# A change to a kernel

A Trainium2 kernel in raw Bass. Each change is traced through the code before it is run; then its result is given, and at the end why.

## The inputs

From the reference program:

~~~python
D_MODEL = 2048
BATCH = 1
SEQ = 256
DEPTH = 2
N_MIXERS = 2
N_ATTN_LAYERS = (DEPTH + 1) // 2
N_CONV_LAYERS = DEPTH // 2
HEAD_DIM = 128
N_HEADS = D_MODEL // HEAD_DIM
N_KV_HEADS = 4
N_REP = N_HEADS // N_KV_HEADS
IDX_HEADS = 16
IDX_DIM = 64
TOPK_MAX = 256
Q_BLOCK = 128
CONV_WIDTH = 3
FFN_HIDDEN = int(math.ceil(8 * D_MODEL / 3 / 256) * 256)
ROPE_THETA = 10000.0
RMS_EPS = 1e-6
Q_COLS = N_HEADS * HEAD_DIM
KV_COLS = N_KV_HEADS * HEAD_DIM
QI_COLS = IDX_HEADS * IDX_DIM
ATTN_IN_COLS = Q_COLS + 2 * KV_COLS + QI_COLS + IDX_DIM + IDX_HEADS
ATTN_SPLITS = (Q_COLS, Q_COLS + KV_COLS, Q_COLS + 2 * KV_COLS,
               Q_COLS + 2 * KV_COLS + QI_COLS, Q_COLS + 2 * KV_COLS + QI_COLS + IDX_DIM)
kernel_name = "hybrid_dsa_shortconv_swiglu"
_drawn_inputs = setup_inputs
def setup_inputs(seed: int = 0) -> dict:
    key = jax.random.key(seed)
    ks = jax.random.split(key, 16)
    f32 = jnp.float32
    def w(k, shape, fan_in):
        return jax.random.normal(k, shape, f32) * (fan_in ** -0.5)
    def gain(k, shape):
        return 1.0 + 0.02 * jax.random.normal(k, shape, f32)
    na, nc = N_ATTN_LAYERS, N_CONV_LAYERS
    return {
        "x": jax.random.normal(ks[0], (BATCH, SEQ, D_MODEL), f32),
        "attn_norm": gain(ks[1], (na, D_MODEL)),
        "attn_w_in": w(ks[2], (na, D_MODEL, ATTN_IN_COLS), D_MODEL),
        "attn_q_norm": gain(ks[3], (na, HEAD_DIM)),
        "attn_k_norm": gain(ks[4], (na, HEAD_DIM)),
        "attn_w_out": w(ks[5], (na, N_HEADS * HEAD_DIM, D_MODEL), N_HEADS * HEAD_DIM),
        "conv_norm": gain(ks[6], (nc, D_MODEL)),
        "conv_w_in": w(ks[7], (nc, D_MODEL, 3 * D_MODEL), D_MODEL),
        "conv_w": w(ks[8], (nc, CONV_WIDTH, D_MODEL), CONV_WIDTH),
        "conv_w_out": w(ks[9], (nc, D_MODEL, D_MODEL), D_MODEL),
        "ffn_norm": gain(ks[10], (DEPTH, D_MODEL)),
        "ffn_w_gate": w(ks[11], (DEPTH, D_MODEL, FFN_HIDDEN), D_MODEL),
        "ffn_w_up": w(ks[12], (DEPTH, D_MODEL, FFN_HIDDEN), D_MODEL),
        "ffn_w_down": w(ks[13], (DEPTH, FFN_HIDDEN, D_MODEL), FFN_HIDDEN),
    }
def setup_inputs(seed=0):
    import zlib
    import numpy as np
    out = dict(_drawn_inputs(seed))
    spreads = {}
    factors = {'attn_q_norm': 8.0, 'attn_k_norm': 8.0, 'conv_norm': 2.828, 'ffn_norm': 3.277}
    for name, (base, spread) in spreads.items():
        noise = np.random.default_rng([zlib.crc32(name.encode()), seed]).standard_normal(out[name].shape)
        drawn = base * np.exp(spread * noise) if base else spread * noise
        out[name] = jnp.asarray(drawn.astype(out[name].dtype))
    for name, factor in factors.items():
        out[name] = (out[name] * factor).astype(out[name].dtype)
    return out
~~~

## The kernel

This version passes the check below. Parts that the changes do not touch are left out, as marked.

~~~python
from contextlib import ExitStack
import numpy as np
import concourse.bass as bass
from concourse import mybir
from concourse.alu_op_type import AluOpType as ALU
ACT = mybir.ActivationFunctionType
F32 = mybir.dt.float32
F32R = mybir.dt.float32r
AX_X = mybir.AxisListType.X
P = 128
TOK = 256
D = 2048
KT = D // P
HEADS, KV, REP, HD = 16, 4, 4, 128
IH, ID = 16, 64
F = 5632
FT = F // P
TOPK = 64
EPS = 1e-6
RING = 4
SLOT = 1024
WIDE, NARROW = 512, 256
# ... lines 23 to 29 left out
S_AO = S_QKV + KV * 12
# ... lines 31 to 33 left out
S_CO = S_CV + 8 * 12
S_GU1 = S_CO + 4 * 8
S_DN1 = S_GU1 + (FT // 4) * 16
S_END = S_DN1 + 4 * 22
def trunk(nc, x, attn_w_in, attn_w_out, conv_w_in, conv_w_out, w_gate, w_up, w_down,
          gains, head_gains, conv_taps, tables, mats, bounds, out):
    with ExitStack() as ctx:
        def sb(name, shape, dt=F32, stack=ctx):
            return stack.enter_context(nc.sbuf_tensor(name, shape, dt))
        def sem(name):
            return ctx.enter_context(nc.semaphore(name))
        stage = sb("stage", [P, RING, SLOT])
        w_hi = sb("w_hi", [P, RING, SLOT], F32R)
        w_lo = sb("w_lo", [P, RING, SLOT], F32R)
        xs = sb("xs", [P, KT, 2 * TOK], F32R)
        res = sb("res", [P, KT, TOK])
# ... lines 50 to 53 left out
        cross = sb("cross", [P, 4, TOK])
        total = sb("total", [P, 4, TOK])
# ... lines 56 to 94 left out
        hs = sb("hs", [P, FT, 2 * TOK], F32R, stack=whole)
        whole.close()
        rows = [buf[:, :, :].rearrange("p (a b) t -> p a (b t)", a=2) for buf in (square, sums, gated, cross)]
# ... lines 98 to 102 left out
        ps = ctx.enter_context(nc.psum_tensor("ps", [P, 8, 512], F32))
        COS_H, SIN_H, COS_I, SIN_I = (tab[:, i, :] for i in range(4))
        ps_heads = ps[:, 4:7, :].rearrange("p b c -> p (b c)")
        IDENT, MEAN_D = (mat[:, i, :] for i in range(2))
        MEAN_H, ROT_H, ROT_I, DUP, DUP_ROT = (mat_a[:, i, :] for i in range(5))
# ... lines 108 to 111 left out
        loaded = [sem(f"loaded{i}") for i in range(RING)]
        v_loaded = [sem(f"v_loaded{i}") for i in range(RING)]
        hi_done = sem("hi_done")
        lo_done = sem("lo_done")
        slot_used = sem("slot_used")
# ... lines 117 to 120 left out
        res_added = sem("res_added")
# ... lines 122 to 185 left out
        gate_summed = sem("gate_summed")
# ... lines 187 to 189 left out
        up_summed = sem("up_summed")
        up_scaled = sem("up_scaled")
        hidden_done = sem("hidden_done")
        hidden_hi = sem("hidden_hi")
        hidden_ready = sem("hidden_ready")
        cv_cross = sem("cv_cross")
        cv_summed = sem("cv_summed")
        cv_scaled = sem("cv_scaled")
        zeros_set = sem("zeros_set")
        z_ready = sem("z_ready")
        tap_step = sem("tap_step")
        y_done = sem("y_done")
        y_hi = sem("y_hi")
# ... lines 203 to 212 stand in the diff
        def per_tile(ap, width):
            return ap.unsqueeze(2).to_broadcast([P, ap.shape[1], width])
        index_scores = prob[:, :].rearrange("p (h c) -> p h c", h=4)
        def chunk(a, h):
            return slice(P * h, P * (h + 1)) if a == 0 else slice(512 + TOK * h, 512 + TOK * (h + 1))
        def heads(ap, a):
            return (ap[:, 0:512] if a == 0 else ap[:, 512:1536]).rearrange("p (h c) -> p h c", h=4)
        def merged(*steps):
            out = {}
            for part_steps in steps:
                for at, some in part_steps.items():
                    out[at] = out.get(at, []) + some
            return out
        X_BANKS = (2, 6)
# ... lines 227 to 229 left out
        X_GAINED = (gated, total)
# ... lines 231 to 233 left out
        def _(sp):
            def load(n, pos, rows_of, width):
                k = rows_of.shape[0] // P
                if not isinstance(n, int) or n >= RING:
                    sp.wait_ge(lo_done, n - (RING - 1))
                dst = stage[:, pos, 0:k * width].rearrange("p (k n) -> p k n", k=k)
                sp.dma_start(dst, rows_of.rearrange("(k p) n -> p k n", p=P)).then_inc(loaded[pos], 16)
            def load_block(n, w, base, col, width, tiles):
                per = SLOT // width if width >= NARROW else 4
                for s in range(tiles // per):
                    load(n + s, s % RING, w[s * per * P:(s + 1) * per * P, base:][:, bass.ds(col, width)], width)
            def load_x(j):
                sp.dma_start(xin[:, :, WIDE * j:WIDE * (j + 1)],
                             x[:, WIDE * j:WIDE * (j + 1)].rearrange("(a p) n -> p a n", p=P)).then_inc(in_x[j], 16)
            sp.dma_start(mat.ap(), mats[:, 0:2, :]).then_inc(in_ident, 16)
# ... lines 249 to 251 left out
            for c in range(4):
                rows_of = w_in[c * WIDE:(c + 1) * WIDE, D + 2 * KV * HD:]
                load(S_KI + 2 * c, 2 * c % RING, rows_of[:, IH * ID:IH * ID + ID + IH], ID + IH)
                load(S_KI + 2 * c + 1, (2 * c + 1) % RING, rows_of[:, 0:NARROW], NARROW)
                if c < 2:
                    load_x(c + 2)
            with sp.Fori(1, 4) as i:
                load_block(S_QI + 4 * i, w_in, D + 2 * KV * HD, NARROW * i, NARROW, KT)
            with sp.Fori(0, KV) as g:
                n = S_QKV + 12 * g
                for s in range(4):
                    rows4 = slice(s * 4 * P, (s + 1) * 4 * P)
                    sp.wait_ge(lo_done, n + s - (RING - 1))
                    dst = stage[:, s, :].rearrange("p (k n) -> p k n", k=4)
                    for side, arrived in ((0, loaded[s]), (1, v_loaded[s])):
                        src = w_in[rows4, D + side * KV * HD:][:, bass.ds(HD * g, HD)]
                        sp.dma_start(dst[:, :, side * HD:(side + 1) * HD],
                                     src.rearrange("(k p) n -> p k n", p=P)).then_inc(arrived, 16)
                load_block(n + 4, w_in, 0, WIDE * g, NARROW, KT)
                load_block(n + 8, w_in, NARROW, WIDE * g, NARROW, KT)
            def load_wide(first, w, tiles):
                slots = tiles // 2
                with sp.Fori(0, 2) as i:
                    for u in range(2):
                        for s in range(slots):
                            load(first + 2 * slots * i + u * slots + s, (u * slots + s) % RING,
                                 w[s * 2 * P:(s + 1) * 2 * P, WIDE * u:][:, bass.ds(2 * WIDE * i, WIDE)], WIDE)
            def load_ffn(first, layer):
                with sp.Fori(0, FT // 4) as i:
                    load_block(first + 16 * i, w_gate[layer], 0, WIDE * i, WIDE, KT)
                    load_block(first + 16 * i + 8, w_up[layer], 0, WIDE * i, WIDE, KT)
            load_wide(S_AO, attn_w_out, KT)
            load_ffn(S_GU0, 0)
            load_wide(S_DN0, w_down[0], FT)
            with sp.Fori(0, 8) as i:
                for u, base in enumerate((D, 2 * D, 0)):
                    col = NARROW * i if u < 2 else (P * i) * 2
                    load_block(S_CV + 12 * i + 4 * u, conv_w_in, base, col, NARROW, KT)
# ... lines 290 to 304 stand in the diff
            def stream(n, banks, width, tiles, moving, ready=None, count=P, place=0, after=None,
                       only=None, every=1):
                per = SLOT // width if width >= NARROW else 4
                step = width if width >= NARROW else count
                for s in only or range(tiles // per):
                    pe.wait_ge(lo_done, n + every * s + 1)
                    for kk in range(per):
                        k = s * per + kk
                        if ready is not None:
                            ready(k)
                        rhs = moving(k)
                        for m in range((width + P - 1) // P):
                            at = slice(kk * step + m * P, kk * step + m * P + count)
                            bank = ps[0:count, banks[m], :]
                            slot = (place + every * s) % RING
                            full = (bank, w_hi[:, slot, at], rhs)
                            low = (bank[:, TOK:], w_lo[:, slot, at], rhs[:, 0:TOK])
                            last = k == tiles - 1
                            if last:
                                pe.matmul(*low, start=False, stop=False)
                                mm = pe.matmul(*full, start=False, stop=True)
                            else:
                                pe.matmul(*full, start=k == 0, stop=False)
                                mm = pe.matmul(*low, start=False, stop=False)
                    mm.then_inc(slot_used, 1)
                    for other in (after or {}).get(s, ()):
                        other()
            low_banks, high_banks = (0, 1, 2, 3), (4, 5, 6, 7)
            def xs_tile(k):
                return xs[:, k, :]
            def hs_tile(k):
                return hs[:, k, :]
            def xs_wait(stage_no):
                def ready(k):
                    if k % 4 == 0:
                        pe.wait_ge(xs_ready, 4 * stage_no + k // 4 + 1)
                return ready
# ... lines 342 to 345 left out
            def turn_x(j):
                pe.wait_ge(in_x[j], 16)
                if j >= 2:
                    pe.wait_ge(res_added, j - 1)
                for m in range(4):
                    for a in range(2):
                        at = TOK * (m % 2) + P * a
                        mm = pe.transpose(ps[:, X_BANKS[j % 2] + m // 2, at:at + P],
                                          xin[:, a, (4 * j + m) * P:(4 * j + m + 1) * P], IDENT)
                mm.then_inc(x_turned, 1)
            def ki_turn():
# ... lines 357 to 360 left out
                for a in range(2):
                    mm = pe.transpose(ps[:, 5, a * P:a * P + 80], kiwi[0:80, a * P:(a + 1) * P], IDENT[0:80, 0:80])
                mm.then_inc(ki_turned, 1)
            def qi_turn(i):
# ... lines 365 to 369 left out
                for m in range(2):
                    mm = pe.matmul(ps[:, 7, m * TOK:(m + 1) * TOK], ROT_I, total[:, m, :], start=True, stop=True)
                mm.then_inc(qi_turned, 1)
            def score_heads(i):
# ... lines 374 to 377 left out
                for h in range(4):
                    half = slice(ID * (h % 2), ID * (h % 2) + ID)
                    for a, (c0, c1) in enumerate(COLS):
                        mm = pe.matmul(ps[:, 4 + h, c0:c1], qir[half, h // 2, a * P:(a + 1) * P],
                                       kir[half, 0:c1 - c0], start=True, stop=True)
                mm.then_inc(score_made, 1)
            for j in range(3):
                turn_x(j)
            for c in range(4):
                stream(S_KI, (4,), ID + IH, KT, xs_tile, xs_wait(0), count=ID + IH, only=(c,), every=2)
# ... lines 388 to 390 left out
            pe.wait_ge(res_added, 4)
            stream(S_QI + 4, (2, 3), NARROW, KT, xs_tile,
                   after={0: [lambda: stat(0)], 2: [lambda: qi_turn(0)], 3: [ki_turn]})
            pe.wait_ge(qi_summed, 2)
            stream(S_QI + 8, (0, 1), NARROW, KT, xs_tile,
                   after={1: [lambda: score_heads(0)], 2: [lambda: qi_turn(1)]})
            pe.wait_ge(qi_summed, 3)
            stream(S_QI + 12, (2, 3), NARROW, KT, xs_tile,
                   after={0: [lambda: score_heads(1)], 2: [lambda: qi_turn(2)]})
            def turn_kvq(g):
# ... lines 401 to 404 left out
                for a in range(2):
                    mm = pe.transpose(ps[:, 5, a * P:(a + 1) * P], raw[:, 1, a * P:(a + 1) * P], IDENT)
                mm.then_inc(v_made, 1)
                pe.wait_ge(q_gained, 2 * g + 1)
                for m in range(2):
                    mm = pe.matmul(ps[:, 6, m * TOK:(m + 1) * TOK], ROT_H, gated[:, m, :], start=True, stop=True)
                mm.then_inc(q_turned, 1)
            def turn_q23(p):
                pe.wait_ge(q_gained, 2 * p + 2)
                for m in range(2):
                    mm = pe.matmul(ps[:, 7, m * TOK:(m + 1) * TOK], ROT_H, gated[:, 2 + m, :], start=True, stop=True)
                mm.then_inc(q_turned, 1)
            def vars_q(p):
                pe.wait_ge(q_squared, 2 * p + 2)
                pe.wait_ge(v_ready, p + 1)
                for a in range(2):
                    for h in range(REP):
                        mm = pe.matmul(ps[:, 5, 4 * a + h:4 * a + h + 1], square[:, h, a * P:(a + 1) * P],
                                       MEAN_H[:, 0:1], start=True, stop=True)
                mm.then_inc(q_var, 1)
            def logits(p):
# ... lines 426 to 428 left out
                for a, (c0, c1) in enumerate(COLS):
                    for h in range(REP):
                        mm = pe.matmul(ps_heads[:, chunk(a, h)], qr[:, h, a * P:(a + 1) * P], kr[:, 0:c1 - c0],
                                       start=True, stop=True)
                    mm.then_inc(s_made, 1)
            def turn_prob(p):
                for a, blocks in enumerate((range(4), range(4, 12))):
                    pe.wait_ge(prob_ready, 2 * p + a + 1)
                    for c in blocks:
                        mm = pe.transpose(ps_heads[:, c * P:(c + 1) * P], prob[:, c * P:(c + 1) * P], IDENT)
                    mm.then_inc(pt_made, 1)
# ... lines 440 to 473 left out
            last = KV - 1
            for j in range(4):
# ... lines 476 to 479 left out
                else:
                    pe.wait_ge(res_added, 3 + j)
                stream(S_AO + 8 * j, (low_banks, high_banks)[j % 2], WIDE, KT, hs_tile, None if j else ao_ready,
                       after=None if j else {0: [lambda: turn_q23(last), lambda: vars_q(last)],
                                             1: [lambda: logits(last)],
                                             4: [lambda: turn_prob(last), lambda: outputs(last)]})
            def project(first, q, tiles, waits, ready=None):
                slots = tiles // 2
                with pe.Fori(0, 2) as i:
                    for u in range(2):
                        waits(u)
                        pe.wait_ge(res_added, 4 * q + 2 * i + u - 1)
                        stream(first + 2 * slots * i + slots * u, (low_banks, high_banks)[u], WIDE, tiles,
                               hs_tile, ready, place=slots * u % RING)
            def ffn(layer, first, q):
                def body(i, first_time):
# ... lines 496 to 498 left out
                    else:
                        pe.wait_ge(gate_summed, fb)
                    stream(first + 16 * i, low_banks, WIDE, KT, xs_tile, xs_wait(q) if first_time else None,
                           after={6: [lambda: stat(q)]} if first_time else None)
                    if first_time:
                        pe.wait_ge(stat_root, q + 1)
                    else:
                        pe.wait_ge(up_summed, fb)
                    stream(first + 16 * i + 8, high_banks, WIDE, KT, xs_tile)
                body(0, True)
                with pe.Fori(1, FT // 4) as i:
                    body(i, False)
            def down(layer, first, q):
                blocks = (FT // 4) * (layer + 1)
                def waits(u):
                    pe.wait_ge(up_summed if u else gate_summed, blocks)
                def ready(k):
                    if k in (0, FT - 4):
                        pe.wait_ge(hidden_ready, blocks if k else blocks - 1)
                project(first, q, FT, waits, ready)
            ffn(0, S_GU0, 1)
            down(0, S_DN0, 2)
            def conv(i, first_time):
# ... lines 522 to 526 left out
                stream(n, (0, 1), NARROW, KT, xs_tile, xs_wait(2) if first_time else None)
                if not first_time:
                    pe.wait_ge(cv_summed, 3 * i - 1)
                stream(n + 4, (2, 3), NARROW, KT, xs_tile)
                if first_time:
                    stat(2)
                else:
                    pe.wait_ge(cv_summed, 3 * i)
                stream(n + 8, (4, 5), NARROW, KT, xs_tile)
            conv(0, True)
            with pe.Fori(1, 8) as i:
                conv(i, False)
            def co_waits(u):
                pe.wait_ge(cv_summed, 23 + u)
            def y_wait(k):
                if k in (0, KT - 2):
# ... lines 543 to 572 stand in the diff
                for j in range(at, at + slots):
                    n = first + per_loop * i + j
                    act.wait_ge(loaded[j % RING], 16 * ((first + j) // RING + 1) + 16 * (per_loop // RING) * i)
                    if first + j >= RING:
                        act.wait_ge(slot_used, n - (RING - 1))
                    nc.scalar.activation(w_hi[:, j % RING, :], stage[:, j % RING, :], ACT.Copy).then_inc(hi_done, 1)
            def take_cross(banks, dst, n_done, sem_out, count=P):
                act.wait_ge(slot_used, n_done)
                b0, b1 = banks
                nc.scalar.activation(dst, ps[0:count, b0:b1, TOK:], ACT.Copy).then_inc(sem_out, 1)
            def stat(no):
                act.wait_ge(stat_made, no + 1)
                act.wait_ge(const_set, 2)
                nc.scalar.activation(rms[:, :], ps[:, 7, 0:TOK], ACT.Sqrt, bias=eps[:, 0:1]).then_inc(stat_root, 1)
            def res_square(rb):
                act.wait_ge(res_added, rb + 1)
# ... lines 589 to 591 left out
                nc.scalar.activation(square[:, :, :], res[:, j4:j4 + 4, :], ACT.Square).then_inc(res_squared, 1)
            def res_high(rb):
                act.wait_ge(res_gained, rb + 1)
                j4 = 4 * (rb % 4)
                nc.scalar.activation(xs[:, j4:j4 + 4, 0:TOK], gated[:, :, :], ACT.Copy).then_inc(res_hi, 1)
            def steps_between(first, slots, steps, per_loop=0, i=0, at=0):
                for j in range(slots):
                    split(first, 1, per_loop, i, at + j)
                    for step in steps.get(j, ()):
                        step()
            act.dma_start(gain.ap(), gains).then_inc(in_gain, 16)
            def x_copy(j):
                act.wait_ge(x_turned, j + 1)
                b = X_BANKS[j % 2]
                nc.scalar.activation(res[:, 4 * j:4 * j + 4, :].rearrange("p m t -> p (m t)"),
                                     ps[:, b:b + 2, :].rearrange("p b c -> p (b c)"), ACT.Copy).then_inc(res_added, 1)
            x_copy(0)
            for j in range(4):
# ... lines 610 to 612 left out
                nc.scalar.activation(xs[:, 4 * j:4 * j + 4, 0:TOK], X_GAINED[j % 2][:, :, :],
                                     ACT.Copy).then_inc(res_hi, 1)
                for n in (2 * j, 2 * j + 1):
                    act.wait_ge(loaded[n % RING], 16 * (n // RING + 1))
                    if n >= RING:
                        act.wait_ge(slot_used, n - (RING - 1))
                    w = START_WIDTHS[n % 2]
                    nc.scalar.activation(w_hi[:, n % RING, 0:w], stage[:, n % RING, 0:w], ACT.Copy).then_inc(hi_done, 1)
# ... lines 621 to 625 left out
            def ki_halves():
                act.wait_ge(slot_used, 7)
                nc.scalar.activation(cross[0:80, 0, :], ps[0:80, 4, TOK:], ACT.Copy).then_inc(ki_cross, 1)
            def weights_of_heads():
                act.wait_ge(ki_turned, 1)
                nc.scalar.activation(wt[:, :, :], ps[:, 5, 0:TOK].rearrange("p (a c) -> p a c", a=2)[:, :, ID:ID + IH],
                                     ACT.Copy, scale=IH ** -0.5 * ID ** -0.5).then_inc(wt_ready, 1)
# ... lines 633 to 645 left out
            def gain_k(g):
# ... lines 647 to 653 left out
                nc.scalar.activation(k_gn[:, :], raw[:, 0, :], ACT.Copy, scale=hgain[:, 1:2]).then_inc(k_gained, 1)
# ... lines 655 to 668 left out
            def values(p):
                act.wait_ge(v_made, p + 1)
                nc.scalar.activation(vt[:, :, :], ps[:, 5, 0:TOK].rearrange("p (a c) -> p a c", a=2),
                                     ACT.Copy).then_inc(v_ready, 1)
# ... lines 673 to 683 left out
            def copy_pt(p):
                for a, (c0, c1) in enumerate(((0, 512), (512, 1536))):
                    act.wait_ge(pt_made, 2 * p + a + 1)
                    nc.scalar.activation(pt[:, c0:c1], ps_heads[:, c0:c1], ACT.Copy).then_inc(pt_copied, 1)
            def out_high(p):
                for a in range(2):
                    act.wait_ge(o_made, 2 * p + a + 1)
                    nc.scalar.activation(hs[:, bass.ds(4 * p, 4), a * P:(a + 1) * P],
                                         ps[:, 4 + a, :].rearrange("p (h q) -> p h q", h=4), ACT.Copy).then_inc(o_hi, 1)
# ... lines 693 to 695 left out
            def head_steps(p, at):
                steps = ([lambda: qkv_halves(p, 2)], [lambda: root_k(p), lambda: gain_q(p, 1), lambda: values(p)],
# ... lines 698 to 714 left out
            low_banks, high_banks = (0, 4), (4, 8)
            def res_steps(rb, n_done, last=False):
                def halves():
                    act.wait_ge(res_added, rb)
                    take_cross((low_banks, high_banks)[rb % 2], cross[:, :, :], n_done, res_cross)
                if last:
                    return {3: [halves]}
                if rb % 4 == 3:
                    return {3: [halves], 4: [lambda: res_high(rb), lambda: res_square(rb)]}
                return {3: [halves], 4: [lambda: res_square(rb)], 5: [lambda: res_high(rb)]}
            def project(first, q, tiles, before):
                slots = tiles // 2
                for j in range(4):
                    steps_between(first, slots, before, at=slots * j)
                    before = res_steps(4 * q + j, first + slots * (j + 1), last=q == 4)
                return before
            def hidden_tiles(fb):
                return hs[:, bass.ds(4 * fb, 4), 0:TOK]
            def gate_steps(fb, done, n_done):
                def halves():
                    if done or not isinstance(fb, int) or fb:
                        act.wait_ge(up_summed, fb + done)
                    take_cross(low_banks, cross[:, :, :], n_done, gate_cross)
                def silu():
                    act.wait_ge(gate_scaled, fb + done + 1)
                    nc.scalar.activation(gated[:, :, :], gated[:, :, :], ACT.Silu).then_inc(gate_silu, 1)
                return {11: [halves], 12: [silu]}
            def up_steps(fb, done, n_done):
                def halves():
                    act.wait_ge(gate_summed, fb + done + 1)
                    take_cross(high_banks, cross[:, :, :], n_done, up_cross)
                def high():
                    act.wait_ge(hidden_done, fb + done + 1)
                    nc.scalar.activation(hidden_tiles(fb), total[:, :, :], ACT.Copy).then_inc(hidden_hi, 1)
                return {3: [halves], 4: [high]}
            def ffn(layer, first, q, before):
                done = FT // 4 * layer
                steps_between(first, 16, before | {10: [lambda: stat(q)]} | gate_steps(0, done, first + 8))
                with act.Fori(1, FT // 4) as i:
                    steps = up_steps(i - 1, done, first + 16 * i) | gate_steps(i, done, first + 16 * i + 8)
                    steps_between(first, 16, steps, 16, i)
                return up_steps(FT // 4 - 1, done, first + 16 * (FT // 4))
            def conv_steps(i, u, n_done):
                def halves():
                    if isinstance(i, int) and i == 0 and u == 0:
                        act.wait_ge(res_added, 12)
                    else:
                        act.wait_ge(cv_summed, 3 * i + u)
                    take_cross((2 * u, 2 * u + 2), cross[:, 0:2, :], n_done, cv_cross)
                def high():
                    act.wait_ge(y_done, i + 1)
                    nc.scalar.activation(hs[:, bass.ds(2 * i, 2), 0:TOK], total[:, 0:2, :], ACT.Copy).then_inc(y_hi, 1)
                return {(7, 11, 3)[u]: [halves]} | ({4: [high]} if u == 2 else {})
            def conv(before):
                steps_between(S_CV, 12, before | conv_steps(0, 0, S_CV + 4) | {10: [lambda: stat(2)]}
                              | conv_steps(0, 1, S_CV + 8))
                with act.Fori(1, 8) as i:
                    n = S_CV + 12 * i
                    steps_between(S_CV, 12, conv_steps(i - 1, 2, n) | conv_steps(i, 0, n + 4)
                                  | conv_steps(i, 1, n + 8), 12, i)
                return conv_steps(7, 2, S_CO)
            before = project(S_AO, 1, KT, last_head_steps)
            before = ffn(0, S_GU0, 1, before)
            before = project(S_DN0, 2, FT, before)
            before = conv(before)
            before = project(S_CO, 3, KT, before)
# ... lines 781 to 798 stand in the diff
            def split(first, slots, per_loop=0, i=0, at=0):
                for j in range(at, at + slots):
                    n = first + per_loop * i + j
                    dve.wait_ge(hi_done, n + 1)
                    p = j % RING
                    tt(w_lo[:, p, :], stage[:, p, :], f32(w_hi[:, p, :]), ALU.subtract).then_inc(lo_done, 1)
            def steps_between(first, slots, steps, per_loop=0, i=0, at=0):
                for j in range(slots):
                    split(first, 1, per_loop, i, at + j)
                    for step in steps.get(j, ()):
                        step()
            def stat_sum_step(no):
                dve.wait_ge(sums_done, 4 * no + 4)
                nc.vector.tensor_reduce(colsum[:, :], sums[:, :, :].rearrange("p m t -> p t m"), AX_X,
                                        ALU.add).then_inc(stat_sum, 1)
# ... lines 814 to 816 left out
            def res_gain(rb):
                dve.wait_ge(res_added, rb + 1)
                q, j = divmod(rb, 4)
                tt(gated[:, :, :], res[:, 4 * j:4 * j + 4, :], per_tile(gain[:, q, 4 * j:4 * j + 4], TOK),
# ... lines 821 to 826 left out
            def res_sums(rb):
                dve.wait_ge(res_squared, rb + 1)
                if rb % 4:
                    dve.wait_ge(sums_done, rb)
                    tt(sums[:, :, :], sums[:, :, :], square[:, :, :], ALU.add).then_inc(sums_done, 1)
                else:
                    nc.vector.tensor_copy(sums[:, :, :], square[:, :, :]).then_inc(sums_done, 1)
            def res_steps(rb):
                q, j = divmod(rb, 4)
                bank = 4 * (rb % 2)
                def add():
                    dve.wait_ge(res_cross, rb - 3)
                    tt(total[:, :, :], ps[:, bank:bank + 4, 0:TOK], cross[:, :, :], ALU.add).then_inc(res_summed, 1)
                    dve.wait_ge(res_summed, rb - 3)
                    now = res[:, 4 * j:4 * j + 4, :]
                    tt(now, now, total[:, :, :], ALU.add).then_inc(res_added, 1)
                if q == 4:
                    return {3: [add]}
                steps = {3: [add], 4: [lambda: res_gain(rb)], 5: [lambda: res_low(rb)],
                         6: [lambda: res_sums(rb)]}
                if j == 3:
                    return {3: [add, lambda: res_gain(rb)], 4: [lambda: res_low(rb)],
                            5: [lambda: res_sums(rb), lambda: stat_sum_step(q)]}
                return steps
            def project(first, q, tiles, before):
                slots = tiles // 2
                for j in range(4):
                    steps_between(first, slots, before, at=slots * j)
                    before = res_steps(4 * q + j)
                return before
            def x_gain(j):
                dve.wait_ge(res_added, j + 1)
# ... lines 859 to 864 left out
            for j in range(4):
# ... lines 866 to 870 left out
                for n in (2 * j, 2 * j + 1):
                    dve.wait_ge(hi_done, n + 1)
                    p, w = n % RING, START_WIDTHS[n % 2]
                    tt(w_lo[:, p, 0:w], stage[:, p, 0:w], f32(w_hi[:, p, 0:w]), ALU.subtract).then_inc(lo_done, 1)
            dve.wait_ge(in_small, 80)
            def ki_sum():
                dve.wait_ge(ki_cross, 1)
                tt(kiwi[0:80, :], ps[0:80, 4, 0:TOK], cross[0:80, 0, :], ALU.add).then_inc(qi_summed, 1)
# ... lines 879 to 882 left out
            def ki_rope():
# ... lines 884 to 888 left out
                tt(kir[:, :], kir[:, :], k_sq[:, :], ALU.add).then_inc(ki_ready, 1)
                nc.vector.memset(score[:, :], 0.0).then_inc(score_step, 1)
            def qi_sum(i):
# ... lines 892 to 896 left out
                tt(two, ps[:, b0:b1, 0:TOK], cross[:, 0:2, :], ALU.add).then_inc(qi_summed, 1)
# ... lines 898 to 901 left out
            def qi_rope(i):
# ... lines 903 to 909 left out
                tt(qir[:, :, :], gated[:, 0:2, :], square[:, 0:2, :], ALU.add).then_inc(qi_ready, 1)
            def add_scores(i):
                dve.wait_ge(wt_ready, 1)
                dve.wait_ge(rel_done, i + 1)
                for h in range(4):
                    for a, (c0, c1) in enumerate(COLS):
                        dve.wait_ge(score_step, 8 * i + max(1, 2 * h + a))
                        nc.vector.scalar_tensor_tensor(score[:, c0:c1], index_scores[:, h, c0:c1],
                                                       wt[:, a, 4 * i + h:4 * i + h + 1], score[:, c0:c1],
                                                       ALU.mult, ALU.add).then_inc(score_step, 1)
# ... lines 920 to 933 left out
            def make_mask():
# ... lines 935 to 938 left out
                nc.vector.tensor_scalar(mask[:, :], mask[:, :], DROP, None, ALU.add).then_inc(top_step, 1)
                top(TOPK // 2 + 3)
                tt(mask[:, :], mask[:, :], bound[:, 1, :], ALU.min).then_inc(mask_ready, 1)
            def qkv_sum(g, u):
# ... lines 943 to 951 left out
                tt(two, ps[:, b0:b1, 0:TOK], cross[:, 0:2, :], ALU.add).then_inc(qkv_summed, 1)
                dve.wait_ge(qkv_summed, 3 * g + u + 1)
                tt(two, two, bcast(rstd[:, :], 2), ALU.mult).then_inc(qkv_scaled, 1)
            def rope_k(p):
# ... lines 956 to 960 left out
                tt(kr[:, :], kr[:, :], k_sq[:, :], ALU.add).then_inc(k_roped, 1)
# ... lines 962 to 968 left out
            def rope_q(p):
                dve.wait_ge(q_cos, p + 1)
                dve.wait_ge(q_sin, 2 * p + 2)
                tt(qr[:, :, :], qr[:, :, :], sums[:, :, :], ALU.add).then_inc(q_ready, 1)
            def logit(p):
# ... lines 974 to 977 left out
                for a, (c0, c1) in enumerate(COLS):
                    dve.wait_ge(s_made, 2 * p + a + 1)
                    for h in range(REP):
                        nc.vector.scalar_tensor_tensor(prob[:, chunk(a, h)], ps_heads[:, chunk(a, h)],
                                                       q_rt[:, a, h:h + 1], mask[:, c0:c1],
                                                       ALU.mult, ALU.add).then_inc(logit_ready, 1)
# ... lines 984 to 993 left out
            def out_low(p):
                tiles = bass.ds(4 * p, 4)
                for a in range(2):
                    dve.wait_ge(o_hi, 2 * p + a + 1)
                    tt(hs[:, tiles, TOK + a * P:TOK + (a + 1) * P], ps[:, 4 + a, :].rearrange("p (h q) -> p h q", h=4),
                       f32(hs[:, tiles, a * P:(a + 1) * P]), ALU.subtract).then_inc(o_read, 1)
            def kv_q01_steps(g):
                return {7: [lambda: qkv_sum(g, 0)], 11: [lambda: qkv_sum(g, 1)]}
            def head_steps(p, at):
                steps = ([lambda: qkv_sum(p, 2)], [lambda: rope_k(p), lambda: sin_q(p, 0)],
# ... lines 1004 to 1025 left out
            def gate_sum(fb, done):
                dve.wait_ge(gate_cross, fb + done + 1)
                tt(gated[:, :, :], ps[:, 0:4, 0:TOK], cross[:, :, :], ALU.add).then_inc(gate_summed, 1)
            def gate_scale(fb, done):
                dve.wait_ge(gate_summed, fb + done + 1)
                tt(gated[:, :, :], gated[:, :, :], bcast(rstd[:, :], 4), ALU.mult).then_inc(gate_scaled, 1)
            def up_sum(fb, done):
                dve.wait_ge(up_cross, fb + done + 1)
                tt(total[:, :, :], ps[:, 4:8, 0:TOK], cross[:, :, :], ALU.add).then_inc(up_summed, 1)
                dve.wait_ge(up_summed, fb + done + 1)
                tt(total[:, :, :], total[:, :, :], bcast(rstd[:, :], 4), ALU.mult).then_inc(up_scaled, 1)
                dve.wait_ge(up_scaled, fb + done + 1)
                dve.wait_ge(gate_silu, fb + done + 1)
                tt(total[:, :, :], total[:, :, :], gated[:, :, :], ALU.mult).then_inc(hidden_done, 1)
            def hidden_low(fb, done):
                dve.wait_ge(hidden_hi, fb + done + 1)
                tiles = bass.ds(4 * fb, 4)
                tt(hs[:, tiles, TOK:], total[:, :, :], f32(hs[:, tiles, 0:TOK]), ALU.subtract).then_inc(hidden_ready, 1)
# ... lines 1044 to 1047 left out
            def ffn(layer, first, q, before):
                done = FT // 4 * layer
# ... lines 1050 to 1053 left out
            def conv_sum(i, u):
                dst = gated if u == 0 else total
                dve.wait_ge(cv_cross, 3 * i + u + 1)
                tt(dst[:, 0:2, :], ps[:, 2 * u:2 * u + 2, 0:TOK], cross[:, 0:2, :], ALU.add).then_inc(cv_summed, 1)
# ... lines 1058 to 1061 left out
            def conv_z(i):
# ... lines 1063 to 1065 left out
                tt(z[:, :, 2:TOK + 2], gated[:, 0:2, :], total[:, 0:2, :], ALU.mult).then_inc(z_ready, 1)
            def conv_taps(i, which):
                dve.wait_ge(z_ready, i + 1)
                for t in which:
                    for m in range(2):
# ... lines 1071 to 1074 left out
                        else:
                            dve.wait_ge(tap_step, 6 * i + 2 * t + m - 1)
                            ins = nc.vector.scalar_tensor_tensor(ytap[:, m, :], src, tap, ytap[:, m, :],
                                                                 ALU.mult, ALU.add)
                        ins.then_inc(tap_step, 1)
            def conv_gate(i):
                dve.wait_ge(cv_scaled, 3 * i + 3)
                dve.wait_ge(tap_step, 6 * i + 6)
                tt(total[:, 0:2, :], total[:, 0:2, :], ytap[:, :, :], ALU.mult).then_inc(y_done, 1)
            def conv_low(i):
                dve.wait_ge(y_hi, i + 1)
                tiles = bass.ds(2 * i, 2)
                tt(hs[:, tiles, TOK:], total[:, 0:2, :], f32(hs[:, tiles, 0:TOK]), ALU.subtract).then_inc(y_ready, 1)
# ... lines 1088 to 1094 left out
                        5: [lambda: conv_low(i)]}
            def conv(before):
                steps_between(S_CV, 12, before | {7: [lambda: conv_sum(0, 0)],
                                                  10: [lambda: rstd_step(2), lambda: conv_after_stat()]} | u_steps(0))
                with dve.Fori(1, 8) as i:
                    steps_between(S_CV, 12, b_steps(i - 1) | c_steps(i) | u_steps(i), 12, i)
                return b_steps(7)
            def conv_after_stat():
                dve.wait_ge(rstd_ready, 3)
                conv_scale(0, 0)
                nc.vector.memset(z[:, :, 0:2], 0.0).then_inc(zeros_set, 1)
            before = project(S_AO, 1, KT, last_head_steps)
            before = ffn(0, S_GU0, 1, before)
            before = project(S_DN0, 2, FT, before)
# ... lines 1109 to 1125 stand in the diff
            pool.memset(eps[:, 1:2], EPS * HD).then_inc(const_set, 1)
            for j in range(4):
                pool.wait_ge(res_squared, j + 1)
                if j:
                    pool.wait_ge(sums_done, j)
                    nc.gpsimd.tensor_tensor(sums[:, :, :], sums[:, :, :], square[:, :, :], ALU.add).then_inc(sums_done, 1)
                else:
                    nc.gpsimd.tensor_copy(sums[:, :, :], square[:, :, :]).then_inc(sums_done, 1)
            pool.wait_ge(in_small, 80)
            def cos_products(g):
                pool.wait_ge(k_gained, g + 1)
                if not isinstance(g, int):
                    pool.wait_ge(s_made, 2 * g)
                nc.gpsimd.tensor_tensor(kr[:, :], k_gn[:, :], COS_H, ALU.mult).then_inc(k_cos, 1)
# ... lines 1140 to 1144 left out
def shape_constants():
    tables = np.zeros((P, 4, TOK), np.float32)
    pos = np.arange(TOK, dtype=np.float32)
    for at, dim in ((0, HD), (2, ID)):
        inv = np.float32(1.0) / np.float32(10000.0) ** (np.arange(0, dim, 2, dtype=np.float32) / np.float32(dim))
        angle = (pos[None, :] * inv[:, None]).astype(np.float32).astype(np.float64)
        rows = np.arange(P) % (dim // 2)
        tables[:, at] = np.cos(angle)[rows]
        tables[:, at + 1] = np.sin(angle)[rows]
# ... lines 1154 to 1201 left out
~~~

## The check

Each version is built for the chip and then run in the instruction-level simulator with its race detector on. The run must end, and the outputs must be finite and agree with the reference within bounds. A version can fail by a data race, a semaphore race, a deadlock, NaN or inf, wrong values, a read of memory that it has not written, or a refusal by the build. The simulator fills memory that was never written with NaN and refuses most reads of bytes that still belong to an earlier tile.

## Change 1, to the kernel above

~~~diff
--- before.py
+++ after.py
@@ -203,10 +203,8 @@
         y_ready = sem("y_ready")
         row_made = sem("row_made")
         row_ready = sem("row_ready")
-        row_ready_dve = sem("row_ready_dve")
-        last_cross = sem("last_cross")
-        last_summed = sem("last_summed")
-        last_added = sem("last_added")
+        half_made = sem("half_made")
+        out_ready = sem("out_ready")
         stored = sem("stored")
         def bcast(ap, tiles):
             return ap.unsqueeze(1).to_broadcast([P, tiles, ap.shape[1]])
@@ -290,15 +288,13 @@
             load_wide(S_CO, conv_w_out, KT)
             load_ffn(S_GU1, 1)
             load_wide(S_DN1, w_down[1], FT)
-            for j in range(4):
+            for j in range(3):
                 cols = slice(WIDE * j, WIDE * (j + 1))
-                sp.wait_ge(row_ready, j + 1)
-                if j < 3:
-                    sp.dma_start(out[:, cols].rearrange("(a p) n -> p a n", p=P), rows[j]).then_inc(stored, 16)
-                else:
-                    sp.dma_start(out[0:P, cols], rows[j][:, 0, :]).then_inc(stored, 16)
-                    sp.wait_ge(row_ready_dve, 1)
-                    sp.dma_start(out[P:, cols], rows[j][:, 1, :]).then_inc(stored, 16)
+                sp.wait_ge(out_ready, j + 1)
+                sp.dma_start(out[:, cols].rearrange("(a p) n -> p a n", p=P), rows[j]).then_inc(stored, 16)
+            for a in range(2):
+                sp.wait_ge(out_ready, 4 + a)
+                sp.dma_start(out[a * P:(a + 1) * P, 3 * WIDE:], rows[3][:, a, :]).then_inc(stored, 16)
             sp.wait_ge(stored, 80)
         @block.tensor
         def _(pe):
@@ -543,30 +539,48 @@
                     pe.wait_ge(y_ready, 8 if k else 7)
             project(S_CO, 3, KT, co_waits, y_wait)
             ffn(1, S_GU1, 3)
-            def turn_rows(j, tiles):
-                b = 4 * (j % 2) if j < 3 else 0
-                for m in tiles:
+            def turn_rows(j):
+                pe.wait_ge(up_summed, 2 * (FT // 4))
+                if j >= 2:
+                    pe.wait_ge(row_ready, j - 1)
+                b = 4 + 2 * (j % 2)
+                for m in range(4):
                     for a in range(2):
                         mm = pe.transpose(ps[:, b + a, m * P:(m + 1) * P], res[:, 4 * j + m, a * P:(a + 1) * P], IDENT)
-                return mm
-            def turn_block(j):
-                pe.wait_ge(res_added, 17 + j)
-                turn_rows(j, range(4)).then_inc(row_made, 1)
+                mm.then_inc(row_made, 1)
             def hidden_wait(k):
                 if k in (0, FT - 4):
                     pe.wait_ge(hidden_ready, 2 * (FT // 4) if k else 2 * (FT // 4) - 1)
+            def stream_rows(j, ready=None, after=None):
+                n = S_DN1 + 22 * j
+                for s in range(22):
+                    pe.wait_ge(lo_done, n + s + 1)
+                    slot = (n + s) % RING
+                    for kk in range(2):
+                        k = 2 * s + kk
+                        if ready is not None:
+                            ready(k)
+                        cols = slice(kk * WIDE, (kk + 1) * WIDE)
+                        for a in range(2):
+                            bank = ps[:, 2 * j + a, :]
+                            x_hi = hs[:, k, a * P:(a + 1) * P]
+                            x_lo = hs[:, k, TOK + a * P:TOK + (a + 1) * P]
+                            pe.matmul(bank, x_hi, w_hi[:, slot, cols], start=k == 0, stop=False)
+                            pe.matmul(bank, x_hi, w_lo[:, slot, cols], start=False, stop=False)
+                            mm = pe.matmul(bank, x_lo, w_hi[:, slot, cols], start=False, stop=k == FT - 1)
+                            if j == 3 and k == FT - 1 and a == 0:
+                                mm.then_inc(half_made, 1)
+                    mm.then_inc(slot_used, 1)
+                    for other in (after or {}).get(s, ()):
+                        other()
             for j in range(4):
-                if j < 2:
-                    pe.wait_ge(up_summed if j else gate_summed, 2 * (FT // 4))
-                else:
-                    pe.wait_ge(row_ready, j - 1)
-                    pe.wait_ge(res_added, 15 + j)
-                stream(S_DN1 + 22 * j, (low_banks, high_banks)[j % 2], WIDE, FT, hs_tile, None if j else hidden_wait,
-                       place=22 * j % RING, after={9: [lambda: turn_block(j - 1)]} if j else None)
-            pe.wait_ge(row_ready, 3)
-            for half in range(2):
-                pe.wait_ge(last_added, half + 1)
-                turn_rows(3, (2 * half, 2 * half + 1)).then_inc(row_made, 1)
+                if j == 0:
+                    pe.wait_ge(gate_summed, 2 * (FT // 4))
+                elif j >= 2:
+                    pe.wait_ge(row_ready, 4)
+                stream_rows(j, None if j else hidden_wait,
+                            {6: [lambda: turn_rows(0), lambda: turn_rows(1)],
+                             12: [lambda: turn_rows(2), lambda: turn_rows(3)]} if j == 0 else None)
         @block.scalar
         def _(act):
             def split(first, slots, per_loop=0, i=0, at=0):
@@ -781,18 +795,14 @@
             before = ffn(1, S_GU1, 3, before)
             def row_copy(j):
                 act.wait_ge(row_made, j + 1)
-                b = 4 * (j % 2)
+                act.wait_ge(hidden_done, 2 * (FT // 4))
+                b = 4 + 2 * (j % 2)
                 nc.scalar.activation(rows[j], ps[:, b:b + 2, :], ACT.Copy).then_inc(row_ready, 1)
             for j in range(4):
-                steps_between(S_DN1, 22, merged(before, {12: [lambda: row_copy(j - 1)]} if j else {}), at=22 * j)
-                before = res_steps(16 + j, S_DN1 + 22 * (j + 1), last=True)
-            act.wait_ge(slot_used, S_END)
-            act.wait_ge(res_added, 19)
-            for half in range(2):
-                nc.scalar.activation(cross[:, 2 * half:2 * half + 2, :], ps[:, 4 + 2 * half:6 + 2 * half, TOK:],
-                                     ACT.Copy).then_inc(last_cross, 1)
-            act.wait_ge(row_made, 5)
-            nc.scalar.activation(rows[3][:, 0, :], ps[:, 0, :], ACT.Copy).then_inc(row_ready, 1)
+                steps = before if j else merged(before, {10: [lambda: row_copy(0), lambda: row_copy(1)],
+                                                         16: [lambda: row_copy(2), lambda: row_copy(3)]})
+                steps_between(S_DN1, 22, steps, at=22 * j)
+                before = {}
         @block.vector
         def _(dve):
             tt = nc.vector.tensor_tensor
@@ -1109,17 +1119,21 @@
             before = conv(before)
             before = project(S_CO, 3, KT, before)
             before = ffn(1, S_GU1, 3, before)
-            project(S_DN1, 4, FT, before)
-            for half in range(2):
-                tiles = slice(2 * half, 2 * half + 2)
-                dve.wait_ge(last_cross, half + 1)
-                tt(total[:, tiles, :], ps[:, 4 + 2 * half:6 + 2 * half, 0:TOK], cross[:, tiles, :],
-                   ALU.add).then_inc(last_summed, 1)
-                dve.wait_ge(last_summed, half + 1)
-                now = res[:, 12 + 2 * half:14 + 2 * half, :]
-                tt(now, now, total[:, tiles, :], ALU.add).then_inc(last_added, 1)
-            dve.wait_ge(row_made, 5)
-            nc.vector.tensor_copy(rows[3][:, 1, :], ps[:, 1, :]).then_inc(row_ready_dve, 1)
+            def out_sum(j, halves=slice(0, 2)):
+                dve.wait_ge(row_ready, j + 1)
+                if j < 3:
+                    dve.wait_ge(slot_used, S_DN1 + 22 * (j + 1))
+                elif halves.start == 0:
+                    dve.wait_ge(half_made, 1)
+                else:
+                    dve.wait_ge(slot_used, S_END)
+                banks = slice(2 * j + halves.start, 2 * j + halves.stop)
+                tt(rows[j][:, halves, :], rows[j][:, halves, :], ps[:, banks, :], ALU.add).then_inc(out_ready, 1)
+            for j in range(4):
+                steps_between(S_DN1, 22, before, at=22 * j)
+                before = {3: [lambda: out_sum(j)]}
+            out_sum(3, slice(0, 1))
+            out_sum(3, slice(1, 2))
         @block.gpsimd
         def _(pool):
             pool.memset(eps[:, 0:1], EPS).then_inc(const_set, 1)
~~~

### Trace

1. Hunks, in the diff's order.
- Semaphores: `row_ready_dve`, `last_cross`, `last_summed` and `last_added` go; `half_made` and `out_ready` come.
- Sync: stores of `rows[0..2]` wait `out_ready` 1..3; the halves of `rows[3]` wait 4 and 5. The total on `stored` is still 80.
- Tensor: the last down projection uses `hs` as stationary and `w_hi`/`w_lo` as moving, in banks `2*j+a`. `turn_rows` transposes `res` into banks 4..7 after s=6 and s=12 of block 0.
- Scalar: `row_copy` 0..3 now run inside block 0, after splits 10 and 16.
- Vector: `project(S_DN1, 4, ...)` and the tail give way to `out_sum`, which adds PSUM into `rows[j]` and increments `out_ready`.

2. Removed names. The removed waits on `row_ready_dve` and the `last_*` semaphores sat in the removed sync, PE and vector lines. No printed line still uses those names. `res_added` stays at 16 from here on, and no new line waits for 17 or more.

3. Operands and values of `stream_rows`. A slot holds two k rows of 512 columns, as `load_wide` puts them: `w[s*2*P:(s+1)*2*P, ...]` at width `WIDE`. `cols` is kk*512..kk*512+512, and k=2s+kk runs 0..43. Stationary `hs[:, k, a*P:(a+1)*P]` is [128,128] and moving is [128,512], so the output is 128 tokens by 512 features, one 2 KiB bank. That is within the moving and bank limits in the Trainium skill's tensor-engine and PSUM pages. The three products are hi·hi, hi·lo and lo·hi, the same three as before. `start=k == 0` falls only on the first matmul of each bank, and a=0 and a=1 have different banks, so no start clears the other group's bits.

4. Slots and counts. `slot = (n + s) % RING` is absolute. The loader uses `(u*slots+s) % RING` relative to the segment, and scalar and vector use `j % RING` with `at=22*j`. These agree if S_DN1 is a multiple of 4. The printed increments after S_CV (96, 32, 176) are all multiples of 4, and scalar's `(first + j) // RING` in passing code already relies on aligned starts. Each s increments `slot_used` once, on the a=1 matmul. `half_made` sits on the a=0 matmul of k=43 in block 3, a different instruction. Counts hold.

5. Are the banks free? Block 0 writes banks 0 and 1 and block 1 writes 2 and 3, after `gate_summed` 22, which follows the last `gate_sum` read of `ps[:, 0:4, ...]` and, through `gate_cross`, the scalar read. `turn_rows` waits `up_summed` 22, closing banks 4..7. Its j=2 and j=3 wait `row_ready` 1 and 2, so banks 4,5 and then 6,7 have been copied out. Blocks 2 and 3 wait `row_ready` 4. No same-bank overlap is left here.

6. Is `res` complete when transposed? The last `res_added` is 16, for rb=15, and vector waits for it in `res_gain` at the start of the FFN, long before `up_summed` 22. Ordered.

7. Can `row_copy` overwrite live buffers? `rows` are `square`, `sums`, `gated` and `cross`. `row_copy` waits `hidden_done` 22, whose instruction is the last reader of `gated`; `cross` was read by `up_sum`, which precedes it through `up_summed`. `square` and `sums` were last read for statistic 3, before `rstd` scaled any gate. Nothing printed touches them afterwards except `row_copy`, `out_sum` and sync's stores.

8. Block 0 handshake. Scalar's split 10 needs `slot_used` S_DN1+7, that is PE past s=6. PE then runs `turn_rows(0)` and `turn_rows(1)`, needing `up_summed` 22. The vector step numbers of the last up block are left out, but its scalar mates are at 3 and 4. Scalar then copies rows 0 and 1; PE reaches s=12 and needs `row_ready` 1 and 2, which are there. Scalar's split 16 needs PE past s=12; it copies rows 2 and 3. `hidden_wait(40)` falls at s=20. No cycle in block 0.

9. Vector, by hand. The new lines are `for j in range(4): steps_between(S_DN1, 22, before, at=22 * j)` and then `before = {3: [lambda: out_sum(j)]}`. At j=0 `before` is the FFN's remainder, and a lambda is stored afterwards. Which j does that lambda see? It takes no argument and has no default, so it reads the enclosing `_`'s variable `j` when called. `steps_between` has its own local j, which does not matter here. The call comes from `steps_between` of the next trip, when the enclosing j is already 1.

10. Consequence at trip j=1. Vector does splits 22, 23, 24 and 25 of the segment, so `lo_done` reaches S_DN1+26. Step 3 then calls `out_sum(1)`, not `out_sum(0)`. It waits `row_ready` 2, which is met, and then `slot_used` at S_DN1+22·2 = S_DN1+44. PE in block 1 waits `lo_done` n+s+1 = S_DN1+22+s+1. With 26 it can do s=0..3; s=4 needs S_DN1+27. That increment is vector's next split, queued behind the wait. `slot_used` stops at S_DN1+26, 18 short of 44.

11. Can anything else supply it? Only vector's `split` increments `lo_done` in this segment, and only PE's `stream_rows` increments `slot_used`. Scalar can make `w_hi` up to the ring's depth and then stops on `slot_used` or `loaded`; sync stops on `lo_done`. Vector is in order, so the later split cannot pass the wait. The circle is closed.

12. Do the other new lambdas share this? PE's `after` and scalar's `row_copy` lambdas hold literal numbers. The removed `lambda: turn_block(j - 1)` and `row_copy(j - 1)` ran within their own trip, and `res_steps(4 * q + j)` bound j by a call. Only the vector one is deferred across trips.

13. Weighing. Values, banks and buffers up to block 1 close. The late-bound j makes vector wait for all of block 1 before it has split slots 26 onward, on every schedule. No race or bad read was found ahead of it. The forecast is a hang in block 1 of the last down projection, with no output stored.

Verdict before the run: it deadlocks (chance of passing: 3 in 100).

### Result

The version deadlocked.

~~~text
DeadlockException: Deadlock detected!
simulate(): machine quiescent with 52 timeline(s) still parked — deadlock:
  core 0 I-10499: parked on SemWait { wait: SyncWait { sync_type: semaphore, id: 117, ant_name: Some("slot_used"), wait_mode: sem_ge_imm, wait_value: Some(712), wait_reg: None }, receive_overhead_ns: 7 }
  core 0 I-10688: parked on SemWait { wait: SyncWait { sync_type: semaphore, id: 96, ant_name: Some("barrier_Pool_Activation_PE_DVE_SP_gather"), wait_mode: sem_ge_imm, wait_value: Some(4), wait_reg: None }, receive_overhead_ns: 8 }
  core 0 I-10853: parked on SemWait { wait: SyncWait { sync_type: semaphore, id: 116, ant_name: Some("lo_done"), wait_mode: sem_ge_reg, wait_value: None, wait_reg: Some("SP_tmp_1444") }, receive_overhead_ns: 0 }
[cut]
~~~

## Trying a fix

Steps 9 and 10 found this. `slot_used` at 712 is vector's wait in `out_sum(1)`: `S_DN1` is 668 and 668 + 44 = 712. The register wait on `lo_done` is sync's. Binding `j` when the lambda is stored supplies `out_sum(0)` and 690; step 12 found no other deferred capture.

~~~diff
--- before.py
+++ after.py
@@ -1132,5 +1132,5 @@
             for j in range(4):
                 steps_between(S_DN1, 22, before, at=22 * j)
-                before = {3: [lambda: out_sum(j)]}
+                before = {3: [lambda j=j: out_sum(j)]}
             out_sum(3, slice(0, 1))
             out_sum(3, slice(1, 2))
~~~

Trips 1, 2 and 3 now wait for `slot_used` 690, 712 and 734, each the end of a block whose splits vector has already made. `out_ready` still reaches 5, in store order. The patch adds no count and no space. What remains is a fault the hang hid: the new operand layout, the reuse of `rows`, or the final half sums. Those close by reading, so a pass is likely. Chance of passing: 90 in 100.

The patched version passed the check.

The run bears out the cause and the forecast: the patched version passes, though it was not run on a chip. The patch cures the fault. It adds no order beyond the waits the change set out to have, and gives up no overlap or part of the change. The value 668 for `S_DN1` rests partly on left-out definitions; the parked 712 agrees with it. No other printed place needs mending.

## Why change 1 failed

The deciding rule is Python's: a function stored in one trip of a loop and called in the next reads the loop variable as it stands at the call. Before the change `res_steps(4 * q + j)` bound the index by a call. The second rule is in-order waiting: an engine's later split cannot pass its own wait. A chip would hang too (not run), since these are plain semaphore waits.

The trace in hindsight. The forecast was right, and by the true cause. Steps 9 and 10 decided it and hold: the late-read `j`, then a wait 18 above what `slot_used` can reach.

Step 4 took `S_DN1` as a multiple of 4 from partly left-out lines; the message's value and the passing run bear it out. Step 8 left the vector step numbers of the last up block open; the passing run settles that block 0 completes. The trace named no second fault, and none was hidden: the patched version settles the bank, buffer and value doubts of steps 3 to 8 for the simulator only.

To carry over. When emitted steps are stored as lambdas in one trip of a Python loop and called in the next, check which value of the loop variable each reads. Then compare the semaphore value it waits for with what can be reached before the waiting engine's later instructions.
